# A change to a kernel

A Trainium2 kernel in raw Bass. Each change is traced through the code before it is run; then its result is given, and at the end why.

## The inputs

From the reference program:

~~~python
D_MODEL = 1024
BATCH = 1
SEQ = 1024
DEPTH = 2
N_EVEN = (DEPTH + 1) // 2
N_ODD = DEPTH // 2
MLA_HEADS = 8
MLA_NOPE = 64
MLA_ROPE = 32
MLA_V = 64
MLA_Q_RANK = 256
MLA_KV_RANK = 128
MLA_COLS = MLA_Q_RANK + MLA_KV_RANK + MLA_ROPE
MLA_SCALE = (MLA_NOPE + MLA_ROPE) ** -0.5
Q_BLOCK = 128
GDN_HEADS = 8
GDN_DK = 64
GDN_DV = 64
GDN_CONV = 4
GDN_CHUNK = 64
GDN_QKV = GDN_HEADS * (2 * GDN_DK + GDN_DV)
GDN_COLS = GDN_QKV + 2 * GDN_HEADS + GDN_HEADS * GDN_DV
HY_IN = MLA_COLS + GDN_COLS
HY_MIX = MLA_HEADS * MLA_V + GDN_HEADS * GDN_DV
RET_HEADS = 8
RET_DK = D_MODEL // RET_HEADS
RET_DV = 2 * D_MODEL // RET_HEADS
RET_CHUNK = 128
RET_IN = RET_HEADS * (2 * RET_DK + 2 * RET_DV)
RET_MIX = RET_HEADS * RET_DV
N_GROUPS = 4
EXPERTS_PER_GROUP = 8
N_EXPERTS = N_GROUPS * EXPERTS_PER_GROUP
TOP_K_IN_GROUP = 2
EXPERT_FF = 512
MOE_BLOCK = 128
ROPE_BASE = 10000.0
LN_EPS = 1e-5
RMS_EPS = 1e-6
DEEPNORM_ALPHA = (2.0 * DEPTH) ** 0.25
N_MOD = 6
~~~

The reference program's inputs, by name, type and shape:

~~~text
x: float32 [1, 1024, 1024]
c: float32 [1, 1024]
positions: int32 [1, 1024]
ada_w: float32 [2, 1024, 6144]
ada_b: float32 [2, 6144]
ln_mix_g: float32 [2, 1024]
ln_mix_b: float32 [2, 1024]
ln_ffn_g: float32 [2, 1024]
ln_ffn_b: float32 [2, 1024]
hy_w_in: float32 [1, 1024, 2480]
mla_q_norm: float32 [1, 256]
mla_w_uq: float32 [1, 256, 768]
mla_kv_norm: float32 [1, 128]
mla_w_ukv: float32 [1, 128, 1024]
gdn_conv_w: float32 [1, 4, 1536]
gdn_a_log: float32 [1, 8]
gdn_dt_bias: float32 [1, 8]
gdn_norm: float32 [1, 64]
hy_w_out: float32 [1, 1024, 1024]
ret_w_in: float32 [1, 1024, 6144]
ret_gn_g: float32 [1, 2048]
ret_gn_b: float32 [1, 2048]
ret_w_out: float32 [1, 2048, 1024]
moe_w_group: float32 [2, 1024, 4]
moe_b_group: float32 [2, 4]
moe_w_expert: float32 [2, 1024, 32]
moe_b_expert: float32 [2, 32]
moe_w_gate: float32 [2, 32, 1024, 512]
moe_w_up: float32 [2, 32, 1024, 512]
moe_w_down: float32 [2, 32, 512, 1024]
~~~

## The kernel

This version passes the check below. Parts that the changes do not touch are left out, as marked.

~~~python
import math
from contextlib import ExitStack
import numpy as np
import concourse.bass as bass
from concourse import mybir
from concourse.alu_op_type import AluOpType as ALU
P = 128
D = 1024
T = 1024
NT = T // P
KD = D // P
DEPTH = 2
NMOD = 6
# ... lines 14 to 17 left out
HEADS = 8
# ... lines 19 to 27 left out
RDK, RDV = 128, 256
RET_MIX = HEADS * RDV
# ... lines 30 to 44 left out
FIRST = 2
# ... lines 46 to 52 left out
    def __init__(self, eng, sem, base=0):
        self.eng, self.sem, self.base, self.n = eng, sem, base, 0
# ... lines 55 to 60 left out
class Program:
    def __init__(self, nc, io):
        self.nc, self.io = nc, io
        self.keep = ExitStack()
        self.stages, self.left, self.cleared = 0, [], []
    def sb(self, ctx, name, shape, dt=F32):
        return ctx.enter_context(self.nc.sbuf_tensor(name, shape, dt))
    def ps(self, ctx, name, shape, dt=F32):
        return ctx.enter_context(self.nc.psum_tensor(name, shape, dt))
    def sems(self, ctx, tag, *names):
        while self.cleared and self.cleared[0][0] < self.stages:
            for h in self.cleared.pop(0)[1]:
                self.nc.release_semaphore(h)
        got = [self.nc.alloc_semaphore(f"{tag}_{n}") for n in names]
        ctx.callback(self.left.extend, got)
        return got
    def columns(self, t):
        return self.hT[:, :, t * P:(t + 1) * P]
    def keep_warm(self, pe, bank, n):
        for _ in range(n):
            pe.matmul(bank, self.ident[:, :], self.cos[:, :, :].rearrange("p t f -> p (t f)"), start=True, stop=True,
                      skip_group_check=True)
    def clear_left(self):
        nums = [h.num for h in self.left]
        if nums:
            self.nc.clear_and_free_semaphores(list(self.left))
            self.cleared.append((self.stages, [self.nc.alloc_semaphore(f"cleared_{n}", num=n) for n in nums]))
# ... lines 88 to 93 left out
        return ctx.enter_context(self.nc.Block(no_gpsimd_drain=True))
def ada_panel(io, v, kk):
    layer, m = v // NMOD, v % NMOD
    return io["ada_w"][layer, kk * P:(kk + 1) * P, m * D:(m + 1) * D]
def constants(g, x, hw):
    nc, io = g.nc, g.io
# ... lines 100 to 103 left out
    g.before = g.sb(k, "before", [P, P])
# ... lines 105 to 108 left out
    g.cols = g.sb(k, "cols", [P, P])
# ... lines 110 to 124 left out
        rows = g.sb(ctx, "rows", [P, P])
# ... lines 126 to 141 left out
        w_in = g.sems(ctx, "c", *[f"w_in{i}" for i in range(FIRST * KD)])
# ... lines 143 to 270 left out
    def __init__(self, g, ctx, tag, layer, which, norm=None):
        self.g, self.norm = g, norm
        self.pt = [g.ps(ctx, f"{tag}_pt{i}", [P, 512]) for i in range(2)]
        self.turned, self.act_out, self.dve_out = g.sems(ctx, tag, "turned", "act_out", "dve_out")
        self.shift, self.scale = g.mod[:, layer, 3 * which, :], g.mod[:, layer, 3 * which + 1, :]
        if norm:
            self.plain = self.shift, self.scale
            self.folded, = g.sems(ctx, tag, "folded")
            self.scale = g.sb(ctx, f"{tag}_scale", [P, KD])[:, :]
            self.shift = g.sb(ctx, f"{tag}_shift", [P, KD])[:, :]
# ... lines 281 to 288 left out
        for half, out in enumerate((self.act_out, self.dve_out)):
# ... lines 290 to 299 left out
        for kk in range(4):
# ... lines 301 to 305 left out
        for kk in range(4, 8):
# ... lines 307 to 309 left out
def modulate(g, tag, layer, which):
    nc = g.nc
    with ExitStack() as ctx:
        tiles = [Turn(g, ctx, f"{tag}{i}", layer, which) for i in range(2)]
# ... lines 314 to 324 left out
        def _(dve):
            for t in range(NT):
                tiles[t % 2].vector(dve, t // 2, g.columns(t))
def bc(ap, shape):
    return ap.to_broadcast(list(shape))
class GatedDelta:
# ... lines 331 to 336 stand in the diff
        self.egs = sb("egs", [P, NT, HEADS // 2])
        self.rows_dram = g.nc.dram_tensor("gd_rows", [NT * HEADS, P], F32).ap()
        self.inv_dram = [[g.nc.dram_tensor(f"gd_inv{k}{u}", [P, HEADS * 64], F32).ap() for u in range(2)] for k in range(2)]
        self.low_dram = [g.nc.dram_tensor(f"gd_low{u}", [64, 256], F32).ap() for u in range(2)]
class ConvolveWeights:
    def __init__(self, g, ctx):
        self.w = [ctx.enter_context(g.nc.sbuf_tensor(f"gc_w{u}", [P, KD, P], F32, side="right")) for u in range(2)]
        self.w_in = g.sems(ctx, "gc", "w_in0", "w_in1")
        self.cols = g.io["hy_w_in"][0].rearrange("(k p) n -> p k n", p=P)[:, :, MLA_COLS:MLA_COLS + QKV]
    def load(self, sp, m):
        sp.dma_start(self.w[m % 2][:, :, :], self.cols[:, :, m * P:(m + 1) * P]).then_inc(self.w_in[m % 2], 16)
def gdn_convolve(g, o, d, cw):
    nc, io = g.nc, g.io
    H = HEADS
    NQK = 2 * H * GD // P
    with ExitStack() as ctx:
        w, w_in = cw.w, cw.w_in
        acc = [g.sb(ctx, f"gc_acc{u}", [P, T]) for u in range(2)]
        sq = [g.sb(ctx, f"gc_sq{u}", [P, T]) for u in range(2)]
        rn = [g.sb(ctx, f"gc_rn{u}", [P, T]) for u in range(2)]
# ... lines 357 to 363 left out
        rows = g.sb(ctx, "gc_rows", [NT * H, P])
# ... lines 365 to 390 left out
            def panel(n):
                if n >= LAND:
                    sp.wait_ge(added, n - LAND + 1)
                sp.dma_start(land[n % LAND][:, :], ada_panel(io, NMOD + n // KD, n % KD)).then_inc(land_in[n % LAND], 16)
# ... lines 395 to 582 left out
    def __init__(self, g, ctx):
        self.NA = MLA_COLS + 2 * HEADS
        right = lambda name, n: ctx.enter_context(g.nc.sbuf_tensor("hi_" + name, [P, KD, n], F32, side="right"))
        self.wa, self.wg = right("wa", self.NA), right("wg", HEADS * GD)
        self.w_in, self.gate_w_in = g.sems(ctx, "hi", "w_in", "gate_w_in")
# ... lines 588 to 595 left out
    nc, io = g.nc, g.io
# ... lines 597 to 600 left out
        wa, wg, w_in, gate_w_in = hw.wa, hw.wg, hw.w_in, hw.gate_w_in
# ... lines 602 to 614 left out
        pa = [g.ps(ctx, f"hi_pa{i}", [P, 512]) for i in range(2)]
# ... lines 616 to 643 left out
        STEPS = (NMOD - FIRST) * KD
        PER = STEPS // NT
# ... lines 646 to 799 left out
def attention(g, o, cw):
    nc, io = g.nc, g.io
    NB = T // P
    PAIR = HEADS // 2
    ORDER = (0, 1, 2, 3, 4, 5, 6, 7)
    ITEMS = [(m, i, u) for m in range(PAIR) for i in (ORDER if m % 2 == 0 else ORDER[::-1]) for u in range(2)]
    NI = len(ITEMS)
    STEPS = NI // 2
    PIECES = 6
    halves = [ITEMS[n][1] // 4 + 1 for n in range(NI)]
    halves_before = [sum(halves[:n]) for n in range(NI + 1)]
    with ExitStack() as ctx:
        wk, w_in = o.wk, o.wk_in
# ... lines 813 to 825 left out
        (krok, prepd, kept, qfirst, scored, maxed, probs, turned, pTok, pv, invd, normed, mixd) = g.sems(
            ctx, "at", "krok", "prepd", "kept", "qfirst", "scored", "maxed", "probs", "turned", "pTok",
            "pv", "invd", "normed", "mixd")
# ... lines 829 to 946 left out
        def _(dve):
# ... lines 948 to 974 left out
            for s in range(STEPS):
# ... lines 976 to 982 left out
                for half in range(halves[b]):
                    turned_copy(b, half)
# ... lines 985 to 991 stand in the diff
    with ExitStack() as ctx:
        sb = lambda name, shape, dt=F32: g.sb(ctx, "dr_" + name, shape, dt)
        ring = lambda name, n, shape: [sb(f"{name}{i}", shape) for i in range(n)]
# ... lines 995 to 1006 left out
        vn = sb("vn", [P, H, GD])
# ... lines 1008 to 1014 stand in the diff
        S = dict(zip(names, g.sems(ctx, "dr", *names)))
# ... lines 1016 to 1029 left out
        def blocks(n, b, k):
            at = B * (k % 4)
            return d.inv_dram[n][b][B * k:B * k + B, :].rearrange("j (h c) -> h j c", c=64)[:, :, at:at + B]
        @block.sync
        def _(sp):
# ... lines 1035 to 1045 left out
            def low_parts(c):
# ... lines 1047 to 1050 left out
                for k in range(8):
                    at = B * k
# ... lines 1053 to 1081 left out
            for it in TURNS:
# ... lines 1083 to 1086 left out
                if valid(it + 3):
                    low_in(it + 3)
                if valid(it + 2):
                    inverse_in(it + 2)
                if valid(it + 5) and it + 5 >= 2:
# ... lines 1092 to 1097 stand in the diff
            ch = Chain(pool, S["masks"])
            ch.do(pool.memset(state[:, :, :], 0.0))
# ... lines 1100 to 1124 left out
            def joins(c):
                pool.wait_ge(S["blank"], 4)
                pool.wait_ge(S["ltd"], 2 * c + 2)
                for k in range(2):
# ... lines 1129 to 1131 left out
                    for at in range(0, P, 2 * n):
                        to = at % 64 + n
# ... lines 1134 to 1154 left out
        def _(pe):
# ... lines 1156 to 1216 left out
            def solved_values(r):
                wait("xd", 2 * r + 2)
                wait("s12d", r + 1)
                for h in range(H):
                    for i in range(2):
                        q = slice(64 * i, 64 * i + 64)
                        mm = pe.matmul(bank[7][q, h * GD:(h + 1) * GD], SF[r % 2][:, h, q], x[:, h, :], start=True, stop=True,
                                       skip_group_check=True)
                mm.then_inc(S["txm"], 1)
            def scores(b, src, done):
                if src:
                    wait("kdecd", b)
                    wait("vd", b)
# ... lines 1230 to 1235 left out
            def read_out(r):
                wait("vnd", r + 1)
                wait("atd", 2 * r + 2)
# ... lines 1239 to 1244 left out
            def added(r):
                wait("kdecd", r + 1)
                for h in range(H):
# ... lines 1248 to 1253 stand in the diff
                    wait("xd", 2 * r + 4)
                for m in range(4):
# ... lines 1256 to 1259 left out
            for it in TURNS:
# ... lines 1261 to 1265 left out
                if valid(r):
                    predicted(r)
# ... lines 1268 to 1274 stand in the diff
                if valid(l):
                    first_products(l, 1)
# ... lines 1277 to 1279 left out
                if valid(b):
                    scores(b, 0, "atm")
# ... lines 1282 to 1288 stand in the diff
                    last_first(l)
                if valid(b):
# ... lines 1291 to 1294 left out
        def _(act):
# ... lines 1296 to 1300 left out
            def values(b):
                wait("turnv", b + 1)
                if b >= 3:
                    wait("xd", 2 * (b - 2))
                act.copy(f8(v[b % 3]), bank[5][:, :]).then_inc(S["vd"], 1)
# ... lines 1306 to 1471 left out
class Hybrid:
    def __init__(self, g, ctx):
        self.mixT = g.sb(ctx, "mixT0", [P, KD, T])
        self.ab = g.sb(ctx, "gdn_ab", [P, NT, 2 * HEADS])
        self.gate = g.sb(ctx, "gdn_gate", [P, NT, HEADS * GD])
        self.ffn_rows = g.sb(ctx, "ffn1_rows", [2 * KD, P])
        self.ffn_dram = g.nc.dram_tensor("ffn1_rows_dram", [2, D], F32).ap()
        self.ffn_out, self.ffn_in = g.sems(ctx, "ffn1", "out", "in")
# ... lines 1480 to 1482 left out
    def attention_inputs(self, g, ctx):
        self.latT = g.sb(ctx, "latT", [P, 3, T])
        self.wk = g.sb(ctx, "at_wk", [P, HEADS, NOPE])
        self.wk_in, = g.sems(ctx, "at", "wk_in")
# ... lines 1487 to 1492 stand in the diff
        self.g, self.x_dram, self.out_dram = g, x_dram, out_dram
        self.gain_row, self.bias_row = gain, bias
        self.gate = g.mod[:, layer, gate, :]
        sb = lambda name, shape: g.sb(ctx, f"{tag}_{name}", shape)
        self.gate_b = sb("gate_b", [P, D])
        self.gain_b = sb("gain_b", [P, D])
        self.bias_b = sb("bias_b", [P, D])
        self.diag = sb("diag", [P, KD, P])
        if normed:
            self.x_gain, self.x_bias = sb("x_gain", [P, D]), sb("x_bias", [P, D])
        self.x = [sb(f"x{i}", [P, D]) for i in range(self.NX)]
        self.z = [sb(f"z{i}", [P, D]) for i in range(self.NZ)]
        self.stats = sb("stats", [P, 2, 2, 6])
        self.mv = sb("mv", [P, NT, 2])
        self.rstd = sb("rstd", [P, NT])
        self.nmr = sb("nmr", [P, NT])
        names = "rows x_rows x_gained x_done diagd gated gatec zmul zsum stat moments rooted rstdd nmrd normed gained done".split()
        self.S = dict(zip(names, g.sems(ctx, tag, *names)))
        self.x_in = g.sems(ctx, tag, *[f"x_in{i}" for i in range(self.NX)])
        self.stored = g.sems(ctx, tag, *[f"stored{i}" for i in range(self.NZ)])
    def load_rows(self, sp):
        sp.dma_start(self.gain_b[:, :], self.gain_row.partition_broadcast(P)).then_inc(self.S["rows"], 16)
        sp.dma_start(self.bias_b[:, :], self.bias_row.partition_broadcast(P)).then_inc(self.S["rows"], 16)
# ... lines 1516 to 1520 left out
    def store(self, sp, t):
        sp.wait_ge(self.S["done"], t + 1)
        sp.dma_start(self.out_dram[t * P:(t + 1) * P, :], self.z[t % self.NZ][:, :])\
            .then_inc(self.stored[t % self.NZ], 16)
    def first_rows(self, sp):
        if self.normed:
# ... lines 1527 to 1539 stand in the diff
            sp.wait_ge(self.stored[i], 16 * len(range(i, NT, self.NZ)))
    def gate_diag(self, dve):
        for kk in range(KD):
            dve.tensor_scalar(self.diag[:, kk, :], self.g.ident[:, :], self.gate[:, kk:kk + 1], None, ALU.mult)\
                .then_inc(self.S["diagd"], 1)
    def gate_rows(self, pe, banks):
        pe.wait_ge(self.S["diagd"], KD)
        for half in range(2):
            mm = pe.matmul(banks[:, half * 512:(half + 1) * 512], self.g.ones[:, :],
                           self.diag[:, 4 * half:4 * half + 4, :], start=True, stop=True)
        mm.then_inc(self.S["gated"], 1)
    def gate_copy(self, act, banks):
        act.wait_ge(self.S["gated"], 1)
        act.copy(self.gate_b[:, :], banks[:, :]).then_inc(self.S["gatec"], 1)
# ... lines 1554 to 1567 left out
        S, z = self.S, self.z[t % self.NZ]
# ... lines 1569 to 1573 left out
        for n, cols in enumerate([slice(0, D)] if t < NT - 1 else [slice(0, 512), slice(512, D)]):
# ... lines 1575 to 1593 left out
        S, r = self.S, self.rstd[:, t:t + 1]
# ... lines 1595 to 1600 left out
        S, x = self.S, self.x[t % self.NX][:, :]
# ... lines 1602 to 1608 left out
        S, z = self.S, self.z[t % self.NZ]
# ... lines 1610 to 1616 left out
        S = self.S
# ... lines 1618 to 1629 left out
class Router:
    N = NG + NE
    def __init__(self, g, ctx, tag, layer):
        self.g, self.io, self.layer = g, g.io, layer
        right = lambda name, shape: ctx.enter_context(g.nc.sbuf_tensor(f"{tag}_{name}", shape, F32, side="right"))
        self.w, self.bias = right("w", [P, KD, self.N]), right("bias", [P, self.N])
        self.L = right("L", [P, NT, self.N])
        self.w_in, self.b_in, self.sums, self.copied_first, self.copied, self.back, self.done = g.sems(
            ctx, tag, "w_in", "b_in", "sums", "copied_first", "copied", "back", "done")
    def loads(self, sp):
        io, layer = self.io, self.layer
# ... lines 1641 to 1647 left out
    BATCHES = ((0, 2), (4, 1), (6, 1))
    COLUMNS = (0, 512, 256)
    def place(self, t):
        for n, (first, count) in enumerate(self.BATCHES):
# ... lines 1652 to 1654 left out
    def sum_batch(self, pe, n, bank, turn):
        first, count = self.BATCHES[n]
# ... lines 1657 to 1660 left out
        for kk in range(KD):
# ... lines 1662 to 1667 left out
    def copy_half(self, eng, copy, n, h, rows, bank):
        first, count = self.BATCHES[n]
        row, col = self.place(first + h * count)
        part, cols = slice(row, row + self.N), slice(col, col + count * P)
        eng.wait_ge(self.sums, n + 1)
        copy(rows[part, cols], bank[part, cols]).then_inc(self.copied if n else self.copied_first, 1)
    def turn_batch(self, pe, n, bank, rows):
        first, count = self.BATCHES[n]
# ... lines 1676 to 1685 left out
    def add_bias(self, dve, n, bank):
        first, count = self.BATCHES[n]
        if n == 0:
            dve.wait_ge(self.b_in, 32)
        dve.wait_ge(self.back, n + 1)
        halves = bank[:, :].rearrange("p (h c) -> p h c", h=2)[:, :, first * self.N:(first + count) * self.N]
# ... lines 1692 to 1736 stand in the diff
                if t >= 3:
                    pe.wait_ge(rn.S["zmul"], t - 2)
                if mix_dram is not None:
                    pe.wait_ge(tile_in[t], 16)
                products = [(kk, half) for kk in range(nk) for half in range(2)]
# ... lines 1742 to 1753 stand in the diff
            pe.wait_ge(rn.S["zmul"], NT - 2)
            router.sum_batch(pe, 0, early, rn.turn)
            rn.tensor(pe, NT - 1)
            pe.wait_ge(rn.S["zmul"], NT + 1)
# ... lines 1758 to 1763 left out
        def _(dve):
# ... lines 1765 to 1771 left out
            router.add_bias(dve, 1, back[1])
            router.add_bias(dve, 2, back[2])
        @block.scalar
# ... lines 1775 to 1793 stand in the diff
        at = off = 0
        for width in (RDK, RDK, RDV, RDV):
            cols = w_dram[:, :, at:at + HEADS * width].rearrange("p k (h n) -> p k h n", n=width)
            self.parts.append((off, width, cols))
            at += HEADS * width
            off += width
    def load(self, sp, h):
        for off, width, cols in self.parts:
            sp.dma_start(self.w[h % 2][:, :, off:off + width], cols[:, :, h, :]).then_inc(self.w_in[h % 2], 16)
# ... lines 1803 to 1808 stand in the diff
    PAIRED = STEPS // 2
    PER = NT // 2
    KH = KD // 2
    HK = RDK // 2
# ... lines 1813 to 1816 left out
    with ExitStack() as ctx:
        sb = lambda name, shape, dt=F32: g.sb(ctx, f"ret_{name}", shape, dt)
        w, w_in = rw.w, rw.w_in
# ... lines 1820 to 1833 left out
        proj = [sb(f"proj{i}", [P, W]) for i in range(4)]
        qkT = [sb(f"qkT{i}", [P, 2, P]) for i in range(2)]
        scores = [sb(f"scores{i}", [P, P]) for i in range(2)]
        state = [sb(f"state{i}", [P, RDV]) for i in range(2)]
        z = [sb(f"z{i}", [P, RDV]) for i in range(4)]
        zT = [sb(f"zT{i}", [P, RDV]) for i in range(4)]
# ... lines 1840 to 1846 stand in the diff
        p_back = g.ps(ctx, "ret_pback", [P, 512])
        names = ("rows placed rates exps hsums wsums0 wsums one six two_half seven five one_two four_c three_d two_sum three_sum c22 c21 c12 "
                 "taken gated roped turned turnc scored masked out moments logs roots norms gained back backc").split()
        S = dict(zip(names, g.sems(ctx, "ret", *names)))
        stored = g.sems(ctx, "ret", *[f"stored{i}" for i in range(4)])
        block = g.stage(ctx)
        before = lambda s: max(s, 0)
        after = lambda s: s + 1
# ... lines 1855 to 1857 left out
        def first(p, upper):
            return g.hT[:, 0:KH, (2 * p + upper) * P:(2 * p + upper + 1) * P]
        def head_sum(tt, h, n):
            wh, ws = w[h % 2], wsum[h % 2]
# ... lines 1862 to 1864 left out
            return tt(out, a, b, ALU.subtract)
        @block.sync
# ... lines 1867 to 1877 stand in the diff
        @block.gpsimd
        def _(pool):
# ... lines 1880 to 1890 left out
            for h in range(HEADS):
                pool.memset(rate[:, 0, h:h + 1], lg[h]).then_inc(S["placed"], 1)
                pool.memset(rate[:, 1, h:h + 1], -lg[h]).then_inc(S["placed"], 1)
                pool.memset(chunk_decay[:, h:h + 1], math.exp(RDK * lg[h])).then_inc(S["placed"], 1)
# ... lines 1895 to 1920 left out
        def _(pe):
# ... lines 1922 to 1944 left out
            def product_6(Q):
                h, p, wh, ws = parts(Q)
# ... lines 1947 to 1950 left out
            def product_7(Q):
                h, p, wh, ws = parts(Q)
                pe.wait_ge(S["c21"], Q)
                product(pc, hsum[:, 1, :, p, :], ws[:, 1, :, :]).then_inc(S["seven"], 1)
            def product_5(Q):
                h, p, wh, ws = parts(Q)
                pe.wait_ge(S["c12"], Q)
                product(pd, first(p, 1), wh[:, 0:KH, HW:W]).then_inc(S["five"], 1)
            def product_2(Q):
                h, p, wh, ws = parts(Q)
                pe.wait_ge(S["two_sum"], Q + 1)
                product(pa, left(p, 0), wh[:, KH:KD, 0:HW], add=True).then_inc(S["one_two"], 1)
            def product_4(Q):
                h, p, wh, ws = parts(Q)
# ... lines 1965 to 1967 left out
            def product_3(Q):
                h, p, wh, ws = parts(Q)
# ... lines 1970 to 1983 left out
            def output(s):
                t, v = s % NT, proj[s % 4][:, V0:G0]
                pe.wait_ge(S["c21" if s % 2 else "c12"], s // 2 + 1)
# ... lines 1987 to 1996 left out
            def turn_back(s):
                pe.wait_ge(S["gained"], 3 * s + 3)
                pe.wait_ge(S["backc"], before(s))
# ... lines 2000 to 2005 stand in the diff
                    product_1(Q)
# ... lines 2007 to 2013 stand in the diff
                    product_6(Q)
# ... lines 2015 to 2026 left out
                if new:
# ... lines 2028 to 2038 stand in the diff
                    turn_back(e - 1)
        @block.scalar
        def _(act):
            act.dma_start(gain[:, :, :].rearrange("p h n -> p (h n)"), io["ret_gn_g"][0].partition_broadcast(P))\
                .then_inc(S["rows"], 16)
            act.dma_start(bias[:, :, :].rearrange("p h n -> p (h n)"), io["ret_gn_b"][0].partition_broadcast(P))\
                .then_inc(S["rows"], 16)
# ... lines 2046 to 2048 left out
            def take(s):
# ... lines 2050 to 2055 left out
                else:
                    act.wait_ge(S["c21"], s // 2 + 1)
# ... lines 2058 to 2209 left out
    def __init__(self, g, ctx, tag):
        self.weight = g.sb(ctx, f"{tag}_weight", [P, NT, 2])
        self.gate = g.sb(ctx, f"{tag}_gate", [P, D // 2])
        self.gate4 = g.sb(ctx, f"{tag}_gate4", [P, D // 4])
        self.xg = [g.sb(ctx, f"{tag}_xg{u}", [P, SETS, D // 4]) for u in range(UNIT)]
        self.x_in = g.sems(ctx, tag, *[f"x_in{u}" for u in range(UNIT)])
        self.dest = g.sb(ctx, f"{tag}_dest", [P, 2, NBLK], I32)
        self.token = g.sb(ctx, f"{tag}_token", [P, SETS, NBLK + UNIT], I32)
        self.full = g.sb(ctx, f"{tag}_full", [1, NBLK], I32)
        self.expert = g.sb(ctx, f"{tag}_expert", [1, NBLK], I32)
        self.used = g.sb(ctx, f"{tag}_used", [1, 2], I32)
# ... lines 2221 to 2228 left out
def route(g, tag, r, layer, ew, L, x_dram):
    nc, io = g.nc, g.io
    BIG = 99.0
    NH = 4
    with ExitStack() as ctx:
        sb = lambda name, shape, dt=F32: g.sb(ctx, f"{tag}_{name}", shape, dt)
# ... lines 2235 to 2239 left out
        first = sb("first", [P, 2, NT])
# ... lines 2241 to 2256 left out
        B = sb("B", [P, 2, NT, NBLK])
# ... lines 2258 to 2260 left out
        NB = NBLK + UNIT
# ... lines 2262 to 2270 left out
        S = dict(zip(names, g.sems(ctx, tag, *names)))
# ... lines 2272 to 2434 left out
    def __init__(self, g, ctx, tag, x_dram):
        self.gu = g.sb(ctx, f"{tag}_gu{KEPT}", [P, 2, KD, FF])
        self.rows = self.gu[:, :, :, :].rearrange("p a k n -> p (a k n)").rearrange("p (t n) -> p t n", n=D)
        self.x_dram = x_dram
        self.landed, = g.sems(ctx, tag, "x_rows")
    def load(self, sp):
        for t in range(NT):
            sp.dma_start(self.rows[:, t, :], self.x_dram[t * P:(t + 1) * P, :]).then_inc(self.landed, 16)
class ExpertWeights:
    def __init__(self, g, ctx, tag, layer, kept):
        io = g.io
        self.gu = [kept.gu if u == KEPT else g.sb(ctx, f"{tag}_gu{u}", [P, 2, KD, FF]) for u in range(UNIT)]
        self.d = [g.sb(ctx, f"{tag}_d{u}", [P, FF // P, D]) for u in range(UNIT)]
        self.gu_in = g.sems(ctx, tag, *[f"gu_in{u}" for u in range(UNIT)])
        self.d_in = g.sems(ctx, tag, *[f"d_in{u}" for u in range(UNIT)])
        self.gate_w = io["moe_w_gate"][layer].rearrange("e (p k) f -> e p k f", p=P)
        self.up_w = io["moe_w_up"][layer].rearrange("e (p k) f -> e p k f", p=P)
        self.down_w = io["moe_w_down"][layer].rearrange("e (p k) n -> e p k n", p=P)
# ... lines 2453 to 2470 left out
    nc, io = g.nc, g.io
# ... lines 2472 to 2476 left out
        sb = lambda name, shape, dt=F32: g.sb(ctx, f"{tag}_{name}", shape, dt)
# ... lines 2478 to 2486 left out
        pd = [g.ps(ctx, f"{tag}_pd{s}", [P, 512]) for s in range(2)]
        low_gu = pgu[0][:, :].rearrange("p (n c) -> p n c", n=2)
        names = "xt xa gu_a gu_b silu_a silu_b hid_a hid_b hT_a hT_b down_a down_b ya yb asked left cleared gu_free d_free".split()
        S = dict(zip(names, g.sems(ctx, tag, *names)))
# ... lines 2491 to 2747 left out
            def gate_rows(u, used, n):
                reach(dve, slots["stored"][u], (used - 1) * 32)
                for s, (down, done, width) in enumerate((("down_a", "ya", DH), ("down_b", "yb", DQ))):
                    dve.wait_ge(S[down], n)
                    if s and u == 0:
                        dve.sem_inc(S["d_free"], 1)
                    dve.tensor_tensor(y[u][s][:, :], pd[s][:, 0:width], (r.gate if s == 0 else r.gate4)[:, :], ALU.mult)\
                        .then_inc(S[done], 1)
# ... lines 2756 to 2778 left out
def combine(g, tag, r, y_dram, kept, out_dram, layer, ahead=None):
    nc, io = g.nc, g.io
    NR, NB = 4, 3
    with ExitStack() as ctx:
        sb = lambda name, shape: g.sb(ctx, f"{tag}_{name}", shape)
# ... lines 2784 to 2786 left out
        rows = [[sb(f"r{k}_{b}", [P, D]) for b in range(NR)] for k in range(2)]
# ... lines 2788 to 2791 left out
        py = [g.ps(ctx, f"{tag}_py{i}", [P, D]) for i in range(NB)]
        turn = Turn(g, ctx, f"{tag}t", layer + 1, 0, norm=(4, 5)) if ahead else None
        names = "vec_in weighed summed added stat moments rooted rstdd nmrd normed gained done".split()
        S = dict(zip(names, g.sems(ctx, tag, *names)))
        r_in = g.sems(ctx, tag, *[f"r_in{b}" for b in range(NR)])
        stored = g.sems(ctx, tag, *[f"stored{b}" for b in range(NR - 1)])
        stored = stored + ([ahead.last_stored] if ahead else g.sems(ctx, tag, "stored_last"))
# ... lines 2799 to 2893 left out
        def _(pool):
            for t in range(NT):
# ... lines 2896 to 2901 left out
                pool.dma_start(out_dram[t * P:(t + 1) * P, :], z[t % NR][:, :]).then_inc(stored[t % NR], 16)
            for b in range(NR - 1 if ahead else NR):
                pool.wait_ge(stored[b], 16 * (NT // NR))
def moe(g, tag, x_dram, out_dram, layer, logits, router, following=None):
    with ExitStack() as ctx:
# ... lines 2907 to 2913 left out
        ahead = following() if following else None
        combine(g, f"{tag}c", r, g.y_dram, kept, out_dram, layer, ahead)
    return ahead
def turned_rows(g, ctx, tag):
    g.hT = ctx.enter_context(g.nc.sbuf_tensor(f"hT_{tag}", [P, KD, T], F32, side="right"))
def build(nc, io, out):
    g = Program(nc, io)
# ... lines 2921 to 2930 stand in the diff
        hybrid_w = ExitStack()
        hw = HybridWeights(g, hybrid_w)
        g.xin = xctx.enter_context(nc.sbuf_tensor("m0_xin", [P, NT, D], F32, side="right"))
        g.x_in, = g.sems(xctx, "m0", "x_all")
        constants(g, x, hw)
        with ExitStack() as mixer:
# ... lines 2937 to 2946 left out
            with ExitStack() as ctx:
                d = GatedDelta(g, ctx)
# ... lines 2949 to 2969 stand in the diff
_INS = ["x", "c", "positions", "ada_w", "ada_b", "ln_mix_g", "ln_mix_b", "ln_ffn_g", "ln_ffn_b", "hy_w_in",
        "mla_q_norm", "mla_w_uq", "mla_kv_norm", "mla_w_ukv", "gdn_conv_w", "gdn_a_log", "gdn_dt_bias", "gdn_norm",
        "hy_w_out", "ret_w_in", "ret_gn_g", "ret_gn_b", "ret_w_out", "moe_w_group", "moe_b_group", "moe_w_expert",
# ... lines 2973 to 2979 left out
    arrays, io = {}, {}
# ... lines 2981 to 2983 left out
        io[name] = nc.dram_tensor(f"in_{name}_dram", a.shape, _mybir.dt.from_np(a.dtype), kind="ExternalInput").ap()
# ... lines 2985 to 2988 left out
~~~

## The check

Each version is built for the chip and then run in the instruction-level simulator with its race detector on. The run must end, and the outputs must be finite and agree with the reference within bounds. A version can fail by a data race, a semaphore race, a deadlock, NaN or inf, wrong values, a read of memory that it has not written, or a refusal by the build. The simulator fills memory that was never written with NaN and refuses most reads of bytes that still belong to an earlier tile. The race detector takes semaphore waits and drains, with what follows from them, as order. Queue order serves between TensorE's matmuls and transposes, except in the row-tile case below; on another engine it does not order a compute instruction's write after an earlier compute instruction's read, whatever the distance. It also counts as data races, when nothing orders them, two engines on one PSUM bank and 32-partition quadrant, reads included; two matmuls from different row tiles of one tiling mode into one bank and quadrant; and two Pool instructions in which different Q7 cores both read or both write the same 16 partitions, the cores being counted from each operand's start partition. A wait on an engine's compute instruction covers its earlier compute instructions. Most reads of SBUF or PSUM bytes last written under another tensor's name are refused, padding included.

## Change 1, to the kernel above

~~~diff
--- before.py
+++ after.py
@@ -331,6 +331,7 @@
     def __init__(self, g, ctx):
         sb = lambda name, shape: g.sb(ctx, "gd_" + name, shape)
         self.qkvT = sb("qkvT", [P, CT, T])
+        self.out_in = g.sems(ctx, "gd", "out_in0", "out_in1")
         self.beta = sb("beta", [P, NT, HEADS])
         self.gcol = sb("gcol", [P, NT, HEADS])
         self.ek = sb("ek", [P, NT, HEADS])
@@ -985,7 +986,7 @@
                 if a + 2 < NI:
                     normal(a + 2)
                     top(b + 2)
-def delta_rule(g, o, d):
+def delta_rule(g, o, d, out_w):
     nc = g.nc
     H, C, B = HEADS, P, 16
     W = H * GD
@@ -1008,7 +1009,8 @@
         oss, ors = sb("oss", [P, H]), sb("ors", [P, H])
         y = ring("y", 2, [P, H, GD])
         state = sb("state", [P, H // 2, GD])
-        bank = [g.ps(ctx, f"dr_b{i}", [P, 512]) for i in range(8)]
+        halves = {4: out_w.acc[:, 0:512], 5: out_w.acc[:, 512:D]}
+        bank = [halves[i] if i in halves else g.ps(ctx, f"dr_b{i}", [P, 512]) for i in range(8)]
         names = ("masks units zeroed diffd decayd hexp turnk turnv kdecd vd ltm ltd atm atd solved turnedx lms "
                  "qgd kgd pmm pmd tw wt tsub ssub low12 s12d kgm xd qgm txm vnd om kvm std osq ossum ossd ori orsd yd yT "
                  "mixd step blank").split()
@@ -1092,6 +1094,13 @@
                     decays_in(it + 5)
                 if valid(it + 3) and it + 3 >= 2:
                     heads_in(it + 3)
+                if it == NT - 3:
+                    sp.wait_ge(S["turnv"], NT)
+                    out_w.load(sp, 0)
+            sp.wait_ge(S["turnk"], NT)
+            sp.wait_ge(S["atm"], NT)
+            sp.wait_ge(S["kgd"], NT)
+            out_w.load(sp, 1)
             sp.wait_ge(o.ffn_in, 16)
         @block.gpsimd
         def _(pool):
@@ -1248,6 +1257,14 @@
                     mm = pe.matmul(bank[7][part(h), half_cols(h)], kdec[r % 4][:, h, :], vn[:, h, :],
                                    start=True, stop=True, skip_group_check=True)
                 mm.then_inc(S["kvm"], 1)
+            def first_tile(n):
+                if n == 0:
+                    wait("kdecd", NT)
+                    wait("vd", NT)
+                    wait("atd", 2 * NT)
+                wait("mixd", 1)
+                out_w.begin(pe, lambda kk: o.mixT[:, kk, 0:P], sum(out_w.BEGUN[:n]),
+                            out_w.BEGUN[n])
             def output_turn(r):
                 wait("yd", 2 * r + 2)
                 if valid(r + 1):
@@ -1268,7 +1285,7 @@
                 if valid(l):
                     second_products(l, 0)
                 if r == NT - 1:
-                    g.keep_warm(pe, bank[0][:, :], 3)
+                    first_tile(0)
                 if valid(r):
                     state_part(r)
                     solved_values(r)
@@ -1282,7 +1299,7 @@
                 if valid(l):
                     second_products(l, 1)
                 if r == NT:
-                    g.keep_warm(pe, bank[0][:, :], 4)
+                    first_tile(1)
                 if valid(r - 1):
                     output_turn(r - 1)
                 if valid(l):
@@ -1487,6 +1504,30 @@
         self.krT = g.sb(ctx, "krT", [ROPE, T])
         self.v = g.sb(ctx, "mla_v", [P, NT, HEADS * VD])
         self.q = g.sb(ctx, "mla_q", [P, NT, HEADS, QD])
+class HybridOut:
+    BEGUN = (5, 4)
+    def __init__(self, g, ctx, d):
+        self.acc = g.ps(ctx, "mo0_first", [P, D])
+        self.w = d.qkvT
+        self.w_in = d.out_in
+        self.rows = g.io["hy_w_out"][0].rearrange("(k p) n -> p k n", p=P)
+    def at(self, kk):
+        return 8 + kk if kk < 4 else kk
+    def load(self, sp, c):
+        to = self.at(4 * c)
+        sp.dma_start(self.w[:, to:to + 4, :], self.rows[:, 4 * c:4 * c + 4, :]).then_inc(self.w_in[c], 16)
+    def need(self, pe, kk):
+        if kk % 4 == 0:
+            pe.wait_ge(self.w_in[kk // 4], 16)
+    def panel(self, kk, cols):
+        return self.w[:, self.at(kk), cols]
+    def begin(self, pe, tile, first, count):
+        for n in range(first, first + count):
+            kk, half = n // 2, n % 2
+            if half == 0:
+                self.need(pe, kk)
+            cols = slice(half * 512, (half + 1) * 512)
+            pe.matmul(self.acc[:, cols], tile(kk), self.panel(kk, cols), start=(kk == 0), stop=False, skip_group_check=True)
 class ResidualNorm:
     def __init__(self, g, ctx, tag, x_dram, out_dram, layer, gate, gain, bias, NX, NZ, turn, normed):
         self.NX, self.NZ, self.turn, self.normed = NX, NZ, turn, normed
@@ -1527,13 +1568,15 @@
             for out, row in zip((self.x_gain, self.x_bias), self.normed):
                 sp.dma_start(out[:, :], row.partition_broadcast(P)).then_inc(self.S["x_rows"], 16)
         self.load_x(sp, 0)
-    def traffic(self, sp, router):
+    def traffic(self, sp, router, last_tile):
         for t in range(NT + 3):
             if 0 < t < NT:
                 self.load_x(sp, t)
             if t == 1:
                 self.load_rows(sp)
                 router.loads(sp)
+            if t == 3 and last_tile:
+                last_tile()
             if t >= 3:
                 self.store(sp, t - 3)
         for i in range(self.NZ):
@@ -1692,45 +1735,47 @@
         dve.tensor_tensor(self.L[:, first:first + 2 * count, :].rearrange("p (h i) n -> p h i n", h=2),
                           halves.rearrange("p h (i n) -> p h i n", n=self.N),
                           bc(self.bias[:, :].unsqueeze(1).unsqueeze(1), [P, 2, count, self.N]), ALU.add)            .then_inc(self.done, 1)
-def mix_out(g, tag, mixT, nk, w, x_dram, out_dram, layer, router, mix_dram=None, normed=None):
+def mix_out(g, tag, mixT, nk, x_dram, out_dram, layer, router, ahead, mix_dram=None, normed=None):
     nc, io = g.nc, g.io
     with ExitStack() as ctx:
         HELD = NT - 1
         if mix_dram is not None:
-            tiles = g.sb(ctx, f"{tag}_tiles", [P, HELD, nk, P])
-            tile_in = g.sems(ctx, tag, *[f"tile_in{t}" for t in range(NT)])
+            tiles = g.sb(ctx, f"{tag}_tiles", [P, HELD - 1, nk, P])
+            tile_in = [ahead.tile_in] + g.sems(ctx, tag, *[f"tile_in{t}" for t in range(1, NT)])
+            rest = g.sb(ctx, f"{tag}_rest", [P, nk - ahead.EARLY, D])
+            rest_in, = g.sems(ctx, tag, "rest_in")
         turn = Turn(g, ctx, f"{tag}t", layer, 1, norm=(layer, 2 + layer))
         rn = ResidualNorm(g, ctx, tag, x_dram, out_dram, layer, 2, io["ln_mix_g"][layer], io["ln_mix_b"][layer],
                           NX=16 // nk + 1, NZ=16 // nk + 2, turn=turn, normed=normed)
-        ws = g.sb(ctx, f"{tag}_w", [P, nk, D])
-        py = [g.ps(ctx, f"{tag}_py{i}", [P, D]) for i in range(3)]
+        py = [ahead.acc] + [g.ps(ctx, f"{tag}_py{i}", [P, D]) for i in range(1, 3)]
         logit_rows = rn.diag[:, :, :].rearrange("n k p -> n (k p)")
         proj, = g.sems(ctx, tag, "proj")
-        w_in = g.sems(ctx, tag, *[f"w_in{i}" for i in range(nk // 4)])
         block = g.stage(ctx)
-        wr = w.rearrange("(k p) n -> p k n", p=P)
+        begun = sum(ahead.BEGUN)
         early, late, back = py[2], py[0], (py[1], py[2], py[1])
         def load_tile(eng, t):
             if t >= HELD:
-                eng.wait_ge(proj, t - HELD + 1)
-            eng.dma_start(tiles[:, t % HELD, :, :].rearrange("p k c -> p (k c)"), mix_dram[t]).then_inc(tile_in[t], 16)
+                eng.wait_ge(proj, t - HELD + 2)
+            eng.dma_start(tiles[:, (t - 1) % (HELD - 1), :, :].rearrange("p k c -> p (k c)"), mix_dram[t])\
+                .then_inc(tile_in[t], 16)
         def rows_of(kk, t):
-            return mixT[:, kk, t * P:(t + 1) * P] if mix_dram is None else tiles[:, t % HELD, kk, :]
+            if mix_dram is None:
+                return mixT[:, kk, t * P:(t + 1) * P]
+            return tiles[:, (t - 1) % (HELD - 1), kk, :] if t else ahead.tile(kk)
+        def panel(kk, cols):
+            if mix_dram is not None and kk >= ahead.EARLY:
+                return rest[:, kk - ahead.EARLY, cols]
+            return ahead.panel(kk, cols)
         @block.sync
         def _(sp):
             if mix_dram is not None:
-                load_tile(sp, 0)
-            for c in range(nk // 4):
-                sp.dma_start(ws[:, 4 * c:4 * c + 4, :], wr[:, 4 * c:4 * c + 4, :]).then_inc(w_in[c], 16)
+                sp.dma_start(rest[:, :, :], ahead.out_rows[:, ahead.EARLY:nk, :]).then_inc(rest_in, 16)
             rn.first_rows(sp)
             if mix_dram is not None:
                 load_tile(sp, 1)
-            rn.traffic(sp, router)
+            rn.traffic(sp, router, (lambda: load_tile(sp, HELD)) if mix_dram is not None else None)
         @block.tensor
         def _(pe):
-            g.keep_warm(pe, py[1][:, 0:512], 2 if mix_dram is None else 4)
-            rn.gate_rows(pe, py[2])
-            g.keep_warm(pe, py[1][:, 0:512], 2 if mix_dram is None else 5)
             for t in range(NT):
                 if t == 2:
                     pe.wait_ge(rn.S["gatec"], 1)
@@ -1742,12 +1787,19 @@
                 if t == NT - 1:
                     products.sort(key=lambda p: p[1])
                 for n, (kk, half) in enumerate(products):
+                    if t == 0 and n < begun:
+                        continue
+                    if t == 0 and n == nk + 2:
+                        rn.gate_rows(pe, py[2])
                     if t and n == (10 if t < NT - 1 else nk):
                         rn.tensor(pe, t - 1)
-                    if t == 0 and half == 0 and kk % 4 == 0:
-                        pe.wait_ge(w_in[kk // 4], 16)
+                    if t == 0 and half == 0:
+                        if mix_dram is not None and kk == ahead.EARLY:
+                            pe.wait_ge(rest_in, 16)
+                        ahead.need(pe, kk)
                     mm = pe.matmul(py[t % 3][:, half * 512:(half + 1) * 512], rows_of(kk, t),
-                                   ws[:, kk, half * 512:(half + 1) * 512], start=(kk == 0), stop=(kk == nk - 1))
+                                   panel(kk, slice(half * 512, (half + 1) * 512)), start=(kk == 0), stop=(kk == nk - 1),
+                                   skip_group_check=(t == 0))
                     if t == NT - 1 and n == nk - 1:
                         mm.then_inc(proj, 1)
                 mm.then_inc(proj, 1)
@@ -1775,19 +1827,30 @@
         def _(act):
             rn.gate_copy(act, py[2])
             if mix_dram is not None:
-                act.wait_ge(w_in[nk // 4 - 1], 16)
-                for t in range(2, NT):
+                act.wait_ge(rest_in, 16)
+                for t in range(2, HELD):
                     load_tile(act, t)
             rn.scalar(act)
             rn.turn.scalar(act, NT - 1, g.columns(NT - 1))
             for n, bank in ((1, early), (2, late)):
                 for h in range(2):
                     router.copy_half(act, act.copy, n, h, logit_rows, bank)
-class RetentionWeights:
+class RetentionPanels:
     def __init__(self, g, ctx):
+        right = lambda name, shape: ctx.enter_context(g.nc.sbuf_tensor(f"ret_{name}", shape, F32, side="right"))
+        self.w = [right(f"w{u}", [P, KD, 2 * RDK + 2 * RDV]) for u in range(2)]
+        *self.out_in, self.tile_in = g.sems(ctx, "reto", "in0", "in1", "tile")
+class RetentionWeights(HybridOut):
+    BEGUN = (4, 4, 2)
+    FIRST, EARLY = 4, 10
+    def __init__(self, g, ctx, panels):
         self.last_row = ctx.enter_context(g.nc.sbuf_tensor("ret_last_row", [P, D], F32, side="right"))
-        self.w = [ctx.enter_context(g.nc.sbuf_tensor(f"ret_w{u}", [P, KD, 2 * RDK + 2 * RDV], F32, side="right"))
-                  for u in range(2)]
+        self.w = panels.w
+        both = [w[:, :, :].rearrange("p k n -> p (k n)").rearrange("p (k n) -> p k n", n=D) for w in self.w]
+        self.out_panels = [both[0][:, 0:self.FIRST, :], both[1]]
+        self.first_tile = both[0][:, self.FIRST:6, :].rearrange("p k n -> p (k n)").rearrange("p (k c) -> p k c", c=P)
+        self.out_in, self.tile_in = panels.out_in, panels.tile_in
+        self.out_rows = g.io["ret_w_out"][0].rearrange("(k p) n -> p k n", p=P)
         *self.w_in, self.last_stored = g.sems(ctx, "ret", "w_in0", "w_in1", "last_stored")
         w_dram = g.io["ret_w_in"][0].rearrange("(k p) n -> p k n", p=P)
         self.parts = []
@@ -1803,6 +1866,16 @@
     def first_loads(self, sp):
         self.load(sp, 0)
         self.load(sp, 1)
+    def load_out(self, sp, u):
+        cols = slice(self.FIRST, self.EARLY) if u else slice(0, self.FIRST)
+        sp.dma_start(self.out_panels[u], self.out_rows[:, cols, :]).then_inc(self.out_in[u], 16)
+    def need(self, pe, kk):
+        if kk in (0, self.FIRST):
+            pe.wait_ge(self.out_in[kk // self.FIRST], 16)
+    def panel(self, kk, cols):
+        return self.out_panels[0][:, kk, cols] if kk < self.FIRST else self.out_panels[1][:, kk - self.FIRST, cols]
+    def tile(self, kk):
+        return self.first_tile[:, kk, :]
 def retention(g, mix_dram, rw):
     nc, io = g.nc, g.io
     STEPS = HEADS * NT
@@ -1840,7 +1913,8 @@
         stats = [sb(f"stats{i}", [P, 6]) for i in range(2)]
         mv = [sb(f"mv{i}", [P, 2]) for i in range(2)]
         rstd = [sb(f"rstd{i}", [P, 1]) for i in range(2)]
-        pa, pb, pc, pd = (g.ps(ctx, f"ret_p{n}", [P, 512]) for n in "abcd")
+        pa, pb = (g.ps(ctx, f"ret_p{n}", [P, 512]) for n in "ab")
+        pc, pd = rw.acc[:, 0:512], rw.acc[:, 512:D]
         p_turn = g.ps(ctx, "ret_pturn", [P, 512])
         p_scores = g.ps(ctx, "ret_pscores", [P, 512])
         p_out = g.ps(ctx, "ret_pout", [P, 512])
@@ -1867,11 +1941,17 @@
         def _(sp):
             for s in range(STEPS):
                 h, t, Q = s // NT, s % NT, (s + 4) // 2
-                if s % 2 == 0 and Q % PER == 0 and 2 <= Q // PER + 1 < HEADS:
+                if s % 2 == 0 and Q % PER == 0 and 2 <= Q // PER + 1:
                     sp.wait_ge(S["three_d"], Q)
-                    rw.load(sp, Q // PER + 1)
+                    if Q // PER + 1 < HEADS:
+                        rw.load(sp, Q // PER + 1)
+                    else:
+                        rw.load_out(sp, Q // PER + 1 - HEADS)
                 sp.wait_ge(S["backc"], after(s))
                 sp.dma_start(mix_dram[t][:, h * RDV:(h + 1) * RDV], zT[s % 4][:, :]).then_inc(stored[s % 4], 16)
+                if s == STEPS - 4:
+                    sp.wait_ge(stored[0], 16 * (STEPS // 4 - 1))
+                    sp.dma_start(rw.first_tile.rearrange("p k c -> p (k c)"), mix_dram[0]).then_inc(rw.tile_in, 16)
             for i in range(4):
                 sp.wait_ge(stored[i], 16 * (STEPS // 4))
             sp.wait_ge(rw.last_stored, 2 * 16)
@@ -2000,6 +2080,12 @@
                 for i in range(2):
                     mm = pe.transpose(p_back[:, i * P:(i + 1) * P], z[s % 4][:, i * P:(i + 1) * P], g.ident[:, :])
                 mm.then_inc(S["back"], 1)
+            def first_tile(n):
+                if n == 0:
+                    pe.wait_ge(S["c21"], PAIRED)
+                    pe.wait_ge(S["c12"], PAIRED)
+                    pe.wait_ge(rw.tile_in, 16)
+                rw.begin(pe, rw.tile, sum(rw.BEGUN[:n]), rw.BEGUN[n])
             for Q in range(PAIRED + 2):
                 new, chunk, e = Q < PAIRED, 1 <= Q <= PAIRED, 2 * Q - 2
                 if new:
@@ -2007,7 +2093,7 @@
                 if Q == 0:
                     g.keep_warm(pe, p_back[:, :], 3)
                 if Q == PAIRED + 1:
-                    g.keep_warm(pe, pb[:, :], 3)
+                    first_tile(1)
                 if chunk:
                     turn(e)
                 if new:
@@ -2028,11 +2114,11 @@
                     product_2(Q)
                     product_4(Q)
                 if Q == PAIRED:
-                    g.keep_warm(pe, pb[:, :], 3)
+                    first_tile(0)
                 if chunk:
                     output(e + 1)
                 if Q == PAIRED + 1:
-                    g.keep_warm(pe, pb[:, :], 2)
+                    first_tile(2)
                 if new:
                     product_3(Q)
                 if Q >= 2:
@@ -2921,10 +3007,13 @@
     x = io["x"].rearrange("b s d -> (b s) d")
     x1, x2, x3 = (nc.dram_tensor(n, [T, D], F32).ap() for n in ("x1", "x2", "x3"))
     g.y_dram = nc.dram_tensor("expert_rows", [PAIRS, D], F32).ap()
-    mix0, ffn0, mix1, ffn1, logits0, logits1 = (ExitStack() for _ in range(6))
+    mix0, ffn0, mix1, ffn1, logits0, logits1, out1 = (ExitStack() for _ in range(7))
+    routers = []
     def retention_ahead():
+        routers.append(Router(g, logits1, "f1l", 1))
+        panels = RetentionPanels(g, out1)
         turned_rows(g, mix1, "mix1")
-        return RetentionWeights(g, mix1)
+        return RetentionWeights(g, mix1, panels)
     with g.keep:
         xctx = ExitStack()
         turned_rows(g, mix0, "mix0")
@@ -2949,21 +3038,24 @@
                 gdn_convolve(g, o, d, cw)
                 convolve_w.close()
                 mix0.close()
-                delta_rule(g, o, d)
-            router = Router(g, logits0, "f0l", 0)
-            turned_rows(g, ffn0, "ffn0")
-            mix_out(g, "mo0", o.mixT, KD, io["hy_w_out"][0], x, x1, 0, router)
+                out_w = HybridOut(g, ctx, d)
+                delta_rule(g, o, d, out_w)
+                router = Router(g, logits0, "f0l", 0)
+                turned_rows(g, ffn0, "ffn0")
+                mix_out(g, "mo0", o.mixT, KD, x, x1, 0, router, out_w)
         ffn0.close()
         ahead = moe(g, "f0", x1, x2, 0, logits0, router, retention_ahead)
         with ExitStack() as mixer:
             mix_dram = nc.dram_tensor("mix1", [NT, P, RET_MIX], F32).ap()
+            ahead.acc = g.ps(mixer, "mo1_first", [P, D])
             retention(g, mix_dram, ahead)
             mix1.close()
-            router = Router(g, logits1, "f1l", 1)
+            router, = routers
             turned_rows(g, ffn1, "ffn1")
-            mix_out(g, "mo1", None, RET_MIX // P, io["ret_w_out"][0], x2, x3, 1, router, mix_dram,
+            mix_out(g, "mo1", None, RET_MIX // P, x2, x3, 1, router, ahead, mix_dram,
                     (io["ln_ffn_g"][0], io["ln_ffn_b"][0]))
         ffn1.close()
+        out1.close()
         moe(g, "f1", x3, out.rearrange("b s d -> (b s) d"), 1, logits1, router)
     g.clear_left()
     nc.all_engine_barrier()
~~~

### Trace

1. Hunks in order.
 - `GatedDelta` gains semaphores `out_in0/1`.
 - `delta_rule` takes `out_w`. Banks 4 and 5 become halves of `out_w.acc`.
 - SP loads output weights into `qkvT` at `it == NT - 3` and after its loop.
 - PE `first_tile(0/1)` replaces two `keep_warm` calls.
 - New class `HybridOut`.
 - `traffic` gains `last_tile`.
 - `mix_out` loses `ws` and `w_in`, takes `ahead`, holds 6 tiles and `rest`, and moves `gate_rows` to `n == nk + 2` of tile 0.
 - `RetentionPanels` is split off `RetentionWeights`, which gains views of `w0/w1`.
 - `retention`: `pc, pd` are halves of `rw.acc`, SP loads output weights and tile 0, and PE runs `first_tile(0..2)`.
 - `build`: the router for layer 1 is created early, with a new stack `out1`.

2. `qkvT` shape. CT = 1536/128 = 12 and T = D = 1024. `at(kk)` gives 8..11 for kk 0..3 and 4..7 for kk 4..7. Slots 0..3 hold q, 4..7 k, 8..11 v. Load 0 overwrites v, load 1 overwrites k, and q is left alone.

3. Are v's readers finished before load 0? SP waits `turnv >= 8`, the PE transposes of all chunks, and `values(b)` reads bank 5, not `qkvT`. For k, SP waits `turnk`, `atm` and `kgd`, each at 8. The `ltm` scores also read k. A wait on PE covers earlier PE instructions, and the keys' system of chunk 7 has to be solved in any case. The exact spot of the `ltm` call is not printed; nothing printed contradicts the order.

4. Can SP hang at it = 5? Before that wait it has issued `inverse_in(7)`. `low_in(8)`, `heads_in(8)` and `decays_in(10)` are invalid. Later trips have nothing valid at offsets of 2 or more. Turning chunk 7 needs only inputs already loaded. PE first needs `w_in[0]` at r = 7 and `w_in[1]` at r = 8 (n = 8 is kk 4). Load 1 waits for `kgd` of chunk 7, which feeds `predicted(7)`. No cycle appears in the printed lines.

5. Banks 4 and 5. `first_tile(0)` waits `kdecd 8`, `vd 8`, `atd 16`, the last evacuations the author names there. `scores` itself uses `kdecd` and `vd` as its guards. `BEGUN = (5, 4)` runs n = 0..4 and then 5..8. Both halves start at kk 0, n = 0 and n = 1. The Trainium skill's PSUM page says a start clears the written bits of its whole bank for the quadrants written. The two halves are two separate 2 KiB banks, so neither clears the other. Later output matmuls shown use bank 7; those of `output_turn` and `read_out` are left out.

6. Stationary data. `mixT[:, 0..3, 0:P]` presumably comes from attention, and kk 4 from delta chunk 0, covered by `wait("mixd", 1)`. Whether one increment completes chunk 0 is not printed; at r = 7 that work is many trips old.

7. `mix_out` for layer 0. begun = 9, so it resumes with kk 4, half 1. `need` at kk 4 was already met on PE in the former stage. Gate rows run at n = 10, and `gatec` is still waited at t = 2 before `py[2]` is rewritten. `skip_group_check` covers t = 0. PSUM: acc 2 + py 4 + Turn 2 = 8 banks. In `delta_rule`, 6 + 2 = 8.

8. SBUF in layer 0. `qkvT` 48 KiB replaces `ws` 32 KiB. The large parts are 32 (`mixT`) + 16 (gate) + 48 + 16 (rows and diag) + 12 + 16 + 32 (`hT`) = 172 KiB. Does `ctx` hold the attention inputs too? With those 58 KiB the earlier `gdn_convolve` would exceed 208 KiB, so they are gone by then. Room remains for small constants.

9. Retention loads. STEPS = 64, PAIRED = 32, PER = 4. At s = 52, Q = 28, so SP waits `three_d >= 28` (heads 0..6 done) and `load_out(0)` writes `w0` panels 0..3. At s = 60, Q = 32, it waits 32 and `load_out(1)` fills `w1` with rows 4..9. `w0` holds 8*768 = 6144 = 6*1024 elements, and panels 4..5 are 2048 = 16*128, exactly the tile. Head 6 was the last user of `w0`, head 7 of `w1`.

10. Tile 0 from `mix_dram[0]` needs the stores at s = 0, 8, ..., 56, all on `stored[0]`. SP waits 16*15 = 240 after issuing s = 60, which also adds to `stored[0]`. Could a mixture of the 15th and 16th DMAs meet it? The DMA page warns of exactly that. Store 60 is issued after `backc >= 61`, and `backc` 61 rewrites `zT[0]`, the source of store 56. That rewrite presumably itself waits for `stored[0] >= 240`, whose increments then come only from the first fifteen. The writer's wait is in left-out lines, but a ring of four needs the read of store 56 finished before the rewrite. So 240 is already reached when 60 is issued, and the mixture cannot occur.

11. Deadlock at Q = 32? `first_tile(0)` waits `tile_in`, which needs `backc` of step 60, thus `turn_back(60)`, e = 62, e - 2. The lines from `product_2` to `if Q >= 2:` are all printed in the hunk, followed by `turn_back(e - 1)`, step 61. So step 60's turn lies earlier in this trip, ahead of `first_tile(0)`. The ACT/DVE order that yields `backc` is not printed. `three_d` 32 came in trip 31.

12. `pc` and `pd`: `product_7` rewrites `pc` after `c21`, `product_5` rewrites `pd` after `c12`. `first_tile(0)` waits both at 32. (4, 4, 2) gives n = 0..9, kk 0..4, and kk 4 waits `out_in[1]`.

13. `mix_out` for layer 1. It resumes at kk 5. `gate_rows` comes at n = 18 and `rest_in` at n = 20. ACT's `gate_copy` unblocks at n = 18, then loads tiles 2..6 into slots 1..5. Tile 7 goes to slot 0 after `proj >= 2`, when tile 1 is consumed; `load_x(3)` ahead of it needs only tiles that PE reaches without tile 7. Tile 0 stays in `w0`.

14. Space, layer 1: before 57344 + 65536 = 122880 bytes (tiles, `ws`); now 49152 + 24576 + 49152 = 122880 (tiles, `rest`, panels). Equal. The early router adds 1152 + 144 + 1152 bytes per partition during combine and retention, a small growth.

15. Lifetimes on the right side: router, panels, `hT_mix1`, `last_row`. `mix1.close()` frees the top two, `hT_ffn1` takes their place, then `ffn1`, `out1` and `logits1` go in order. The semaphores `out_in` and `tile` belong to `out1`, so they are not cleared between the two stages.

16. No fault is found. The riskiest access is the tile 0 read of `mix_dram[0]`, closed by `sp.wait_ge(stored[0], 16 * (STEPS // 4 - 1))` together with the `backc` order. Residual risk lies in left-out bank users and engine orders. The forecast is a pass.

Verdict before the run: it passes the check (chance of passing: 80 in 100).

### Result

The version passed the check. It also gave the right result on a Trainium2 chip.

## Why change 1 passed

A near version read memory that it had not written, or went out of bounds:

~~~text
RuntimeError: Attempt to read data for psum tensor mo0_py1 (id: 35) accessed memory that's potentially conflicting with
  - dr_b5 (line 69, 
~~~

From that version to this one (the hunks that bear on the fault; 4 others are left out):

~~~diff
--- before.py
+++ after.py
@@ -1010,5 +1010,6 @@
         y = ring("y", 2, [P, H, GD])
         state = sb("state", [P, H // 2, GD])
-        bank = [g.ps(ctx, f"dr_b{i}", [P, 512]) for i in range(8)]
+        halves = {4: out_w.acc[:, 0:512], 5: out_w.acc[:, 512:D]}
+        bank = [halves[i] if i in halves else g.ps(ctx, f"dr_b{i}", [P, 512]) for i in range(8)]
         names = ("masks units zeroed diffd decayd hexp turnk turnv kdecd vd ltm ltd atm atd solved turnedx lms "
                  "qgd kgd pmm pmd tw wt tsub ssub low12 s12d kgm xd qgm txm vnd om kvm std osq ossum ossd ori orsd yd yT "
@@ -1263,5 +1264,5 @@
                     wait("atd", 2 * NT)
                 wait("mixd", 1)
-                out_w.begin(pe, (bank[4][:, :], bank[5][:, :]), lambda kk: o.mixT[:, kk, 0:P], sum(out_w.BEGUN[:n]),
+                out_w.begin(pe, lambda kk: o.mixT[:, kk, 0:P], sum(out_w.BEGUN[:n]),
                             out_w.BEGUN[n])
             def output_turn(r):
@@ -1506,5 +1507,6 @@
 class HybridOut:
     BEGUN = (5, 4)
-    def __init__(self, g, d):
+    def __init__(self, g, ctx, d):
+        self.acc = g.ps(ctx, "mo0_first", [P, D])
         self.w = d.qkvT
         self.w_in = d.out_in
@@ -1520,11 +1522,11 @@
     def panel(self, kk, cols):
         return self.w[:, self.at(kk), cols]
-    def begin(self, pe, banks, tile, first, count):
+    def begin(self, pe, tile, first, count):
         for n in range(first, first + count):
             kk, half = n // 2, n % 2
             if half == 0:
                 self.need(pe, kk)
-            pe.matmul(banks[half], tile(kk), self.panel(kk, slice(half * 512, (half + 1) * 512)), start=(kk == 0),
-                      stop=False, skip_group_check=True)
+            cols = slice(half * 512, (half + 1) * 512)
+            pe.matmul(self.acc[:, cols], tile(kk), self.panel(kk, cols), start=(kk == 0), stop=False, skip_group_check=True)
 class ResidualNorm:
     def __init__(self, g, ctx, tag, x_dram, out_dram, layer, gate, gain, bias, NX, NZ, turn, normed):
@@ -1744,7 +1748,5 @@
         rn = ResidualNorm(g, ctx, tag, x_dram, out_dram, layer, 2, io["ln_mix_g"][layer], io["ln_mix_b"][layer],
                           NX=16 // nk + 1, NZ=16 // nk + 2, turn=turn, normed=normed)
-        py = [g.ps(ctx, f"{tag}_py{i}", [P, D]) for i in range(3)]
-        if mix_dram is None:
-            py = py[1:] + py[:1]
+        py = [ahead.acc] + [g.ps(ctx, f"{tag}_py{i}", [P, D]) for i in range(1, 3)]
         logit_rows = rn.diag[:, :, :].rearrange("n k p -> n (k p)")
         proj, = g.sems(ctx, tag, "proj")
@@ -1912,5 +1914,6 @@
         mv = [sb(f"mv{i}", [P, 2]) for i in range(2)]
         rstd = [sb(f"rstd{i}", [P, 1]) for i in range(2)]
-        pa, pb, pc, pd = (g.ps(ctx, f"ret_p{n}", [P, 512]) for n in "abcd")
+        pa, pb = (g.ps(ctx, f"ret_p{n}", [P, 512]) for n in "ab")
+        pc, pd = rw.acc[:, 0:512], rw.acc[:, 512:D]
         p_turn = g.ps(ctx, "ret_pturn", [P, 512])
         p_scores = g.ps(ctx, "ret_pscores", [P, 512])
@@ -2083,5 +2086,5 @@
                     pe.wait_ge(S["c12"], PAIRED)
                     pe.wait_ge(rw.tile_in, 16)
-                rw.begin(pe, (pc[:, :], pd[:, :]), rw.tile, sum(rw.BEGUN[:n]), rw.BEGUN[n])
+                rw.begin(pe, rw.tile, sum(rw.BEGUN[:n]), rw.BEGUN[n])
             for Q in range(PAIRED + 2):
                 new, chunk, e = Q < PAIRED, 1 <= Q <= PAIRED, 2 * Q - 2
@@ -3036,5 +3039,5 @@
                 convolve_w.close()
                 mix0.close()
-                out_w = HybridOut(g, d)
+                out_w = HybridOut(g, ctx, d)
                 delta_rule(g, o, d, out_w)
                 router = Router(g, logits0, "f0l", 0)
@@ -3045,4 +3048,5 @@
         with ExitStack() as mixer:
             mix_dram = nc.dram_tensor("mix1", [NT, P, RET_MIX], F32).ap()
+            ahead.acc = g.ps(mixer, "mo1_first", [P, D])
             retention(g, mix_dram, ahead)
             mix1.close()
~~~

The change opens tile 0's sum in one stage and finishes it in the next, so the partial sum must survive in PSUM under one owner. It does: `self.acc = g.ps(ctx, "mo0_first", [P, D])` is entered on the stack that encloses both `delta_rule` and `mix_out`. Banks 4 and 5 are its halves, and `py = [ahead.acc] + ...` continues in the same tensor with `start=(kk == 0)`, so no start clears the bits again at n = 9. Layer 1 does the same through `ahead.acc = g.ps(mixer, "mo1_first", [P, D])` and `pc, pd`.

The near version began the sum in `bank[4]` and `bank[5]`, tensors of `delta_rule`'s own stack. It went on in freshly allocated `mo0_py1`, placed first by `py = py[1:] + py[:1]`. With two Turn banks and `py0` ahead of it, `mo0_py1` likely lands on banks 4 and 5, the same bytes. The message names exactly that pair, `mo0_py1` against `dr_b5`; its text is cut after that. The check's rule decides: most reads of bytes last written under another tensor's name are refused, and this one is. The accumulating matmul or a later reader triggers it; the message does not say which. Whether the near version's values would be right on a chip was not run.

The trace in hindsight. The forecast was right. Recounted: layer 0 begins 9 matmuls and resumes at kk 4, half 1; layer 1 begins 10 and resumes at kk 5; `stored[0]` counts s = 0, 4, ..., 56 as 15 stores, 240; layer 1 space is 122880 bytes on both sides. Steps 5 and 7 come nearest the deciding point, with `acc` as two banks and the resumption, but neither asks whether the sum stays under one tensor name and lifetime. The last step names the `mix_dram[0]` read as riskiest instead. Steps 3, 5, 6, 8, 10 and 11 lean on left-out lines: the `ltm` order, bank users, `mixd`, the stack's contents, the `zT` writer's wait, the place of `turn_back(60)`. The pass settles these for the checker.

To carry over. When an accumulation is begun in one stage and finished in another, check that both stages address one PSUM tensor whose stack encloses them both; landing on the same banks under a new name is refused by this check.
